# A change to a kernel

A Trainium2 kernel in raw Bass. Each change is traced through the code before it is run; then its result is given, and at the end why.

## The inputs

From the reference program:

~~~python
D_MODEL = 1024
BATCH = 1
SEQ = 512
DEPTH = 2
N_MIXERS = 2
N_HEADS = 16
A_LATENT = 128
A_VHEAD = 64
IDX_HEADS = 8
IDX_DIM = 64
TOPK_MAX = 256
Q_BLOCK = 128
B_KV_HEADS = 2
B_HEAD_DIM = 64
WINDOW = 128
D_FF = ((8 * D_MODEL + 3 * 256 - 1) // (3 * 256)) * 256
REL_BUCKETS = 32
REL_MAX_DIST = 128
EPS = 1e-6
A_SIZES = [N_HEADS * A_LATENT, A_LATENT, IDX_HEADS * IDX_DIM, IDX_DIM, IDX_HEADS]
A_IN = sum(A_SIZES)
B_SIZES = [N_HEADS * B_HEAD_DIM, B_KV_HEADS * B_HEAD_DIM, B_KV_HEADS * B_HEAD_DIM]
B_IN = sum(B_SIZES)
N_A_LAYERS = (DEPTH + 1) // 2
N_B_LAYERS = DEPTH // 2
kernel_name = "hybrid_dsa_swa_sink_t5bias_swiglu"
_drawn_inputs = setup_inputs
def setup_inputs(seed: int = 0) -> dict:
    key = jax.random.key(seed)
    ks = jax.random.split(key, 20)
    f = jnp.float32
    def w(k, shape, fan_in):
        return jax.random.normal(k, shape, f) * (fan_in ** -0.5)
    def gain(k, shape):
        return 1.0 + 0.02 * jax.random.normal(k, shape, f)
    return {
        "x": jax.random.normal(ks[0], (BATCH, SEQ, D_MODEL), f),
        "rel_bias": 0.5 * jax.random.normal(ks[1], (REL_BUCKETS, N_HEADS), f),
        "attn_norm": gain(ks[2], (DEPTH, D_MODEL)),
        "ffn_norm": gain(ks[3], (DEPTH, D_MODEL)),
        "final_norm": gain(ks[4], (D_MODEL,)),
        "a_w_in": w(ks[5], (N_A_LAYERS, D_MODEL, A_IN), D_MODEL),
        "a_latent_norm": gain(ks[6], (N_A_LAYERS, A_LATENT)),
        "a_w_uv": w(ks[7], (N_A_LAYERS, N_HEADS, A_LATENT, A_VHEAD), A_LATENT),
        "a_w_out": w(ks[8], (N_A_LAYERS, N_HEADS * A_VHEAD, D_MODEL), N_HEADS * A_VHEAD),
        "b_w_in": w(ks[9], (N_B_LAYERS, D_MODEL, B_IN), D_MODEL),
        "b_b_in": 0.02 * jax.random.normal(ks[10], (N_B_LAYERS, B_IN), f),
        "b_sinks": 0.5 * jax.random.normal(ks[11], (N_B_LAYERS, N_HEADS), f),
        "b_w_out": w(ks[12], (N_B_LAYERS, N_HEADS * B_HEAD_DIM, D_MODEL), N_HEADS * B_HEAD_DIM),
        "b_b_out": 0.02 * jax.random.normal(ks[13], (N_B_LAYERS, D_MODEL), f),
        "ffn_w_gate_up": w(ks[14], (DEPTH, D_MODEL, 2 * D_FF), D_MODEL),
        "ffn_w_down": w(ks[15], (DEPTH, D_FF, D_MODEL), D_FF),
    }
def setup_inputs(seed=0):
    import zlib
    import numpy as np
    out = dict(_drawn_inputs(seed))
    spreads = {}
    factors = {'ffn_norm': 2.842,
     'final_norm': 8.289,
     'a_latent_norm': 6.796,
     'b_b_in': 21.914,
     'b_sinks': 31.51,
     'b_b_out': 18.451}
    for name, (base, spread) in spreads.items():
        noise = np.random.default_rng([zlib.crc32(name.encode()), seed]).standard_normal(out[name].shape)
        drawn = base * np.exp(spread * noise) if base else spread * noise
        out[name] = __import__('jax').numpy.asarray(drawn.astype(out[name].dtype))
    for name, factor in factors.items():
        out[name] = (out[name] * factor).astype(out[name].dtype)
    return out
~~~

## The kernel

This version passes the check below. Parts that the changes do not touch are left out, as marked.

~~~python
from contextlib import ExitStack
import numpy as np
import concourse.bass as bass
from concourse import mybir
F32 = mybir.dt.float32
F32R = mybir.dt.float32r
ALU = mybir.AluOpType
ACT = mybir.ActivationFunctionType
P = 128
D = 1024
T = 512
DM = D // P
NB = T // P
FF = 2816
FT = FF // P
H = 16
R = 128
DH = 64
JI = 8
# ... lines 20 to 25 left out
OFF = [0, P, 3 * P, 6 * P]
CAUSAL = 10 * P
OFFB = [0, P, 3 * P, 5 * P]
WIN = 7 * P
# ... lines 30 to 32 left out
S_A1, S_A2, S_AO, S_F0, S_D0 = 0, 3, 11, 15, 37
S_BK, S_BQ, S_BO, S_F1, S_D1, S_END = 53, 54, 58, 62, 84, 100
U_A1, U_A2, U_AO, U_F0, U_D0 = 0, 6, 22, 30, 74
U_BK, U_BQ, U_BO, U_F1, U_D1, U_END = 90, 92, 100, 108, 152, 168
SLOT = 2048
KD = FT // 2
CUT_WIDE, CUT_DOWN = (1024, 2048), (768, KD * P)
def units_through(n):
    for s0, u0, per in ((S_D1, U_D1, 1), (S_F1, U_F1, 2), (S_BO, U_BO, 2), (S_BQ, U_BQ, 2),
                        (S_BK, U_BK, 2), (S_D0, U_D0, 1), (0, 0, 2)):
        if n >= s0:
            return u0 + per * (n - s0 + 1)
# ... lines 45 to 67 left out
def trunk(nc, x_in, rel_bias, attn_norm, ffn_norm, final_norm, a_w_in, a_latent_norm, a_w_uv,
# ... lines 69 to 71 left out
    with ctx:
# ... lines 73 to 80 left out
        w_hi = sb("w_hi", [P, 2, SLOT], F32R)
        w_lo = sb("w_lo", [P, 2, SLOT], F32R)
# ... lines 83 to 104 left out
        oT_hi = sb("oT_hi", [P, DM, T], F32R, am)
        oT_lo = sb("oT_lo", [P, DM, T], F32R, am)
# ... lines 107 to 112 left out
        rsum = sb("rsum", [P, 2, NB], F32, am)
        rinv = sb("rinv", [P, 2, NB], F32, am)
# ... lines 115 to 120 left out
        qi_hi, qi_lo = oT_hi[:, 0:4, :], oT_lo[:, 0:4, :]
        ki_hi, ki_lo = oT_hi[:, 4, :], oT_lo[:, 4, :]
        kw = prob0[:, 0:T]
        c_raw = prob0[:, T:2 * T]
        prob = (prob0[:, :], raw[:, 1, 0:CAUSAL])
# ... lines 126 to 142 left out
        b_prob = sb("b_prob", [P, 2, 2, WIN], F32, bmem)
        bo_hi = sb("bo_hi", [P, DM, T], F32R, bmem)
        bo_lo = sb("bo_lo", [P, DM, T], F32R, bmem)
# ... lines 146 to 151 left out
        b_rsum = sb("b_rsum", [P, 2, 2, NB], F32, bmem)
        b_sinkp = sb("b_sinkp", [P, 2, 2, NB], F32, bmem)
        b_rinv = sb("b_rinv", [P, 2, 2, NB], F32, bmem)
# ... lines 155 to 169 left out
        ps = ctx.enter_context(nc.psum_tensor("ps", [P, 8, T], F32))
# ... lines 171 to 177 left out
        hi_done, lo_done = sem("hi_done"), sem("lo_done")
        unit_done = sem("unit_done")
# ... lines 180 to 183 left out
        x_new = sem("x_new")
        sq_done = sem("sq_done")
        ss_done = sem("ss_done")
        xhi_done, xlo_done = sem("xhi_done"), sem("xlo_done")
# ... lines 188 to 207 left out
        neg_done = sem("neg_done")
        exp_done = sem("exp_done")
        rinv_done, nrm_done = sem("rinv_done"), sem("nrm_done")
# ... lines 211 to 213 left out
        oTh_done, oTl_done = sem("oTh_done"), sem("oTl_done")
# ... lines 215 to 220 left out
        bqh_done, bql_done, bbias_done, blg_done, bneg_done, bexp_done = (
            sem(n) for n in ("bqh_done", "bql_done", "bbias_done", "blg_done", "bneg_done", "bexp_done"))
        bsinkp_done, bsink2_done, brs_done, brinv_done, bnrm_done = (
            sem(n) for n in ("bsinkp_done", "bsink2_done", "brs_done", "brinv_done", "bnrm_done"))
        bpt_done, bpth_done, bptl_done, bo_done, boh_done, bol_done = (
            sem(n) for n in ("bpt_done", "bpth_done", "bptl_done", "bo_done", "boh_done", "bol_done"))
# ... lines 227 to 230 left out
        def pieces(buf, n):
            if S_BQ <= n < S_BO:
# ... lines 233 to 241 left out
        def _(sp):
            def slab(n, it, src):
                for dst, s in src(n % 2):
                    if n >= 2:
                        sp.wait_ge(lo_done, 2 * (n - 1) + 4 * it)
# ... lines 247 to 268 left out
            def feed_forward(layer, s_gu, s_d):
                w = w_gate_up[layer]
                with sp.Fori(0, FT // 2) as i:
                    for v in range(2):
                        slab(s_gu + v, i, two_halves(w, (2 * i + v) * P, (2 * i + v) * P + FF))
                with sp.Fori(0, DM) as m:
# ... lines 275 to 288 left out
            with sp.Fori(0, 4) as i:
# ... lines 290 to 303 left out
            for n in range(S_AO, S_AO + 2):
                slab(n, 0, wide(a_w_out[0], (n - S_AO) * 256))
            toep_in(2, 0)
            toep_in(3, 1)
            with sp.Fori(2, H // 2) as i:
# ... lines 309 to 314 left out
            for n in range(S_AO + 2, S_F0):
                slab(n, 0, wide(a_w_out[0], (n - S_AO) * 256))
            feed_forward(0, S_F0, S_D0)
            slab(S_BK, 0, wide(b_w_in[0], H * DH))
            sp.wait_ge(unit_done, U_BK)
            sp.dma_start(sink[:, :], b_sinks[0:1, :].broadcast_to([P, H])).then_inc(sink_in, 16)
            for n in range(S_BQ, S_BO):
# ... lines 322 to 330 left out
            def bo_slab(n):
                v = raw[:, n % 2, :].rearrange("p (k n) -> p k n", k=DM)
                c0 = (n - S_BO) * 256
                for a in range(2):
                    sp.wait_ge(lo_done, 2 * (n - 1))
# ... lines 336 to 340 left out
            bo_slab(S_BO)
# ... lines 342 to 344 left out
            bo_slab(S_BO + 1)
            pair_in(5)
            pair_in(6)
            bo_slab(S_BO + 2)
            pair_in(7)
            bo_slab(S_BO + 3)
# ... lines 351 to 356 left out
        def _(pool):
            def split_lo(n, it=0):
                for half in range(2):
                    pool.wait_ge(hi_done, 2 * n + half + 1 + 4 * it)
                    nc.gpsimd.tensor_tensor(pieces(w_lo, n)[half], pieces(raw, n)[half],
                                            pieces(w_hi, n)[half].bitcast(F32), ALU.subtract)\
                        .then_inc(lo_done, 1)
# ... lines 364 to 373 left out
            for i in range(1, NB):
                d = OFF[i] - P + i * P
# ... lines 376 to 379 left out
            with pool.Fori(0, 3) as i:
                for v in range(2):
                    split_lo(S_A2 + 2 + v, i)
            split_lo(S_AO)
            def head(hh, it=0):
                h, par = hh + 2 * it, hh % 2
                if hh < H:
# ... lines 387 to 391 left out
                    for i in range(NB):
                        n = (i + 1) * P
                        mask = causal if i == 0 else work[:, OFF[i] - P:OFF[i] - P + n]
# ... lines 395 to 400 left out
                        if hh > 0:
                            pool.wait_ge(neg_done, 4 * h - 3 + i)
                        nc.gpsimd.tensor_tensor(bm[:, OFF[i]:OFF[i] + n], toep[:, par, T - n:T], mask, ALU.add)\
                            .then_inc(bias_done, 1)
                if hh >= 3:
                    c0, p1 = (1 - par) * DH, 1 - par
                    pool.wait_ge(uvh_done, h - 2)
                    nc.gpsimd.tensor_tensor(uv_lo[:, p1, c0:c0 + DH], uv_raw[:, p1, :],
                                            uv_hi[:, p1, c0:c0 + DH].bitcast(F32), ALU.subtract)\
                        .then_inc(uvl_done, 1)
            for hh in range(4):
                head(hh)
                if hh == 1:
                    split_lo(S_AO + 1)
            with pool.Fori(0, (H - 4) // 2) as i:
# ... lines 416 to 419 left out
            for n in range(S_AO + 2, S_F0 + 2):
                split_lo(n)
            def feed_forward(s_gu, s_d):
                with pool.Fori(0, (FT - 2) // 2) as i:
# ... lines 424 to 427 left out
                with pool.Fori(0, (2 * DM - 2) // 2) as i:
# ... lines 429 to 433 left out
            pool.wait_ge(unit_done, U_BK)
# ... lines 435 to 437 left out
            for j in range(DM):
# ... lines 439 to 442 left out
                for a in range(2):
                    if j >= 2:
                        pool.wait_ge(bneg_done, 8 * (j - 1))
                    pool.wait_ge(btoep_full[par], 32 * (j // 2 + 1))
                    nc.gpsimd.tensor_tensor(b_bm[:, par, a, :], b_toep[:, par, a, :], window, ALU.add)\
# ... lines 448 to 450 left out
            for n in range(S_BO + 2, S_F1 + 2):
# ... lines 452 to 454 left out
        def _(pe):
            def mm3(dst, wh, wl, xh, xl, start, stop, **kw):
                nc.tensor.matmul(dst, wh, xh, start=start, stop=False, **kw)
                nc.tensor.matmul(dst, wh, xl, start=False, stop=False, **kw)
                return nc.tensor.matmul(dst, wl, xh, start=False, stop=stop, **kw)
            def tile(dst, n, it, col, ncol, rhs_hi, rhs_lo, k0=0, nk=DM, start=True, stop=True):
                second = (CUT_DOWN if nk == KD else CUT_WIDE)[0] // ncol
                if S_BQ <= n < S_BO:
                    second = 1
                for k in range(nk):
                    if col == 0 and k in (0, second):
                        pe.wait_ge(lo_done, 2 * n + 1 + (k > 0 or second == 1) + 4 * it)
                    c = k * ncol + col
                    last = mm3(dst, w_hi[:, n % 2, c:c + P], w_lo[:, n % 2, c:c + P],
                               rhs_hi(k0 + k), rhs_lo(k0 + k), start and k == 0, stop and k == nk - 1)
                last.then_inc(unit_done, 1)
            def first_tiles(dst, n, e):
                for k in range(DM):
                    if k in (0, CUT_WIDE[0] // 256):
                        pe.wait_ge(lo_done, 2 * n + 1 + (k > 0))
                    pe.wait_ge(xlo_done, DM * e + k + 1)
                    for u in range(2):
                        c = k * 256 + u * P
                        last = mm3(dst[u], w_hi[:, n % 2, c:c + P], w_lo[:, n % 2, c:c + P],
                                   xh(k), xl(k), k == 0, k == DM - 1)
                        if k == DM - 1:
                            last.then_inc(unit_done, 1)
# ... lines 482 to 494 left out
            for m in range(DM):
                if m == 0:
                    pe.wait_ge(x_in_s, 16 * NB)
                if m >= 4:
                    pe.wait_ge(x_new, m - 3)
                for t in range(NB):
                    last = nc.tensor.transpose(ps[:, m % 4, t * P:(t + 1) * P],
                                               x_tok[:, t, m * P:(m + 1) * P], ident)
                last.then_inc(x_tr, 1)
            pe.wait_ge(x_new, DM)
# ... lines 505 to 511 left out
            for i in range(1, NB):
                last = nc.tensor.transpose(ps[:, 7, i * JI:(i + 1) * JI], kw[DH:DH + JI, i * P:(i + 1) * P],
                                           ident[DH:DH + JI, DH:DH + JI])
            last.then_inc(w_tr, 1)
# ... lines 516 to 520 left out
            for i in range(1, NB):
# ... lines 522 to 524 left out
                pe.wait_ge(lo_done, 2 * n + 2)
                for j in range(JI):
# ... lines 527 to 529 left out
                    r = slice(DH * (j % 2), DH * (j % 2) + DH)
                    mm3(ps[:, d % 4, 0:(i + 1) * P], qi_hi[r, j // 2, i * P:(i + 1) * P],
                        qi_lo[r, j // 2, i * P:(i + 1) * P], ki_hi[r, 0:(i + 1) * P],
                        ki_lo[r, 0:(i + 1) * P], True, True).then_inc(dots, 1)
                    c = j * 256 + (h % 2) * P
                    last = mm3(ps[:, 4 + h % 2, :], w_hi[:, n % 2, c:c + P], w_lo[:, n % 2, c:c + P],
                               xh(j), xl(j), j == 0, j == DM - 1)
                last.then_inc(unit_done, 1)
            pe.wait_ge(csq_done, 1)
            nc.tensor.matmul(ps[:, 6, :], ones[:, :], sq[:, 0, :], start=True, stop=True).then_inc(css_sum, 1)
            pe.wait_ge(qa_done, 4)
            tile(ps[:, 5, :], S_A2 + 1, 0, P, 256, xh, xl)
            with pe.Fori(0, 3) as i:
                for v in range(4):
                    pe.wait_ge(qa_done, 4 * i + v + 5)
                    tile(ps[:, 4 + v % 2, :], S_A2 + 2 + v // 2, i, (v % 2) * P, 256, xh, xl)
            pe.wait_ge(cn_done, 1)
            for s in range(NB):
                last = nc.tensor.transpose(ps[:, 7, s * P:(s + 1) * P], c_nrm[:, s * P:(s + 1) * P], ident)
# ... lines 549 to 554 stand in the diff
                    h = k - 2
                    pe.wait_ge(nrm_done, h + 1)
                    for s in range(NB):
                        b, c0 = ((3, 0), (4, 0), (5, 0), (5, 2 * P))[s]
                        if s < 3 and kk >= 3:
                            pe.wait_ge(ptl_done, 3 * h - 2 + s)
                        for i in range(s, NB):
                            last = nc.tensor.transpose(ps[:, b, c0 + (i - s) * P:c0 + (i - s + 1) * P],
                                                       prob[par][:, OFF[i] + s * P:OFF[i] + (s + 1) * P], ident)
                        if s != 2:
                            last.then_inc(pt_done, 1)
                if kk < H:
                    pe.wait_ge(ql_done, k + 1)
                    for b, rows in enumerate(((0, 1), (2,), (3,))):
                        if kk >= 1:
                            pe.wait_ge(neg_done, 4 * k - 2 + b)
                        for i in rows:
                            c0 = P if i == 1 else 0
                            n = (i + 1) * P
                            last = mm3(ps[:, b, c0:c0 + n], q_hi[:, par, i * P:(i + 1) * P],
                                       q_lo[:, par, i * P:(i + 1) * P], cT_hi[:, 0:n], cT_lo[:, 0:n],
                                       True, True)
                        last.then_inc(lg_done, 1)
                if 2 <= kk < H + 2:
                    h = k - 2
                    for s in range(NB):
# ... lines 581 to 585 left out
                            pe.wait_ge(ol_done, h)
                        c0 = (0, 4, 7, 9)[s] * P
                        n = (NB - s) * P
                        last = mm3(ps[:, 6, s * P:T], c_hi[:, s, :], c_lo[:, s, :],
                                   pt_hi[:, par, c0:c0 + n], pt_lo[:, par, c0:c0 + n], s == 0, s == NB - 1)
                    last.then_inc(o_done, 1)
                if 3 <= kk < H + 3:
                    h, p1 = k - 3, 1 - par
                    pe.wait_ge(ol_done, h + 1)
                    pe.wait_ge(uvl_done, h + 1)
                    if p1 == 0 and kk >= 5:
                        pe.wait_ge(oTl_done, (kk - 3) // 2 + it)
                    mm3(ps[:, 7, :], uv_hi[:, p1, :], uv_lo[:, p1, :], o_hi[:, p1, :], o_lo[:, p1, :],
                        p1 == 0, p1 == 1).then_inc(uv_done, 1)
            for kk in range(4):
                step(kk)
            with pe.Fori(0, 5) as i:
                step(4, i)
# ... lines 604 to 616 stand in the diff
                        if j >= 2:
                            pe.wait_ge((gate_done, up_done)[v], FT * layer + j - 1 + 2 * it)
                        tile(ps[:, 2 * (j % 2) + v, :], s_gu + j, it, v * P, 256, xh, xl)
                first_tiles((ps[:, 0, :], ps[:, 1, :]), s_gu, e)
                norm_sum(e)
                ff_tile(1)
                with pe.Fori(0, (FT - 2) // 2) as i:
                    ff_tile(2, i)
                    ff_tile(3, i)
                with pe.Fori(0, DM // 2) as i:
                    for v in range(2):
                        pe.wait_ge(x_new, DM * (e + 1) + v - 1 + 2 * i)
                        for c in range(2):
                            pe.wait_ge(al_done, FT * layer + KD * (c + 1))
# ... lines 631 to 637 stand in the diff
            for u in range(2):
                tile(ps[:, 2 + u, :], S_BQ, 0, u * P, 256, xh, xl)
            pe.wait_ge(kvb_done, 2)
            for s in range(NB):
                last = nc.tensor.transpose(ps[:, 7, s * P:(s + 1) * P], kv[:, 1, s * P:(s + 1) * P], ident)
            last.then_inc(v_tr, 1)
            def b_project(u, half):
                if half == 0:
                    pe.wait_ge(bqr_done, u)
                    pe.wait_ge(lo_done, 2 * (S_BQ + u // 2) + 2)
                n = S_BQ + u // 2
                for k in range(4 * half, 4 * half + 4):
                    c = k * 256 + (u % 2) * P
                    last = mm3(ps[:, 4, :], w_hi[:, n % 2, c:c + P], w_lo[:, n % 2, c:c + P],
                               xh(k), xl(k), k == 0, k == DM - 1)
                if half == 1:
# ... lines 654 to 659 stand in the diff
                    for s in (2 * b, 2 * b + 1):
                        c0 = (s % 2) * 2 * P
                        own = OFFB[s] + (P if s else 0)
                        last = nc.tensor.transpose(ps[:, 5 + b, c0:c0 + P], b_prob[:, par, a, own:own + P], ident)
                        if s < NB - 1:
                            nxt = OFFB[s + 1]
                            last = nc.tensor.transpose(ps[:, 5 + b, c0 + P:c0 + 2 * P],
                                                       b_prob[:, par, a, nxt:nxt + P], ident)
                    last.then_inc(bpt_done, 1)
            for half in range(2):
                b_project(2, half)
            pe.wait_ge(bkl_done, 1)
            pe.wait_ge(bqr_done, 2)
            def b_step(k):
# ... lines 674 to 680 stand in the diff
                        b_turn(h2, 1, k)
                    if k < DM:
                        if a == 0:
                            pe.wait_ge(bql_done, k + 1)
                        r = slice(a * DH, (a + 1) * DH)
                        for b in range(2):
                            if k >= 1:
                                pe.wait_ge(bneg_done, 8 * (k - 1) + 4 * a + 2 * b + 2)
                            for i in (2 * b, 2 * b + 1):
                                n = P if i == 0 else 2 * P
                                c0 = (0, P, 0, 2 * P)[i]
                                k0 = max(i - 1, 0) * P
                                last = mm3(ps[:, 2 * a + b, c0:c0 + n], bq_hi[r, par, i * P:(i + 1) * P],
# ... lines 694 to 701 stand in the diff
                            if s % 2 == 0:
                                pe.wait_ge(bptl_done, 4 * h2 + 2 * a + s // 2 + 1)
                            if a == 0 and s == 0 and k == 2:
                                pe.wait_ge(vl_done, 2)
                            if a == 0 and s == 0 and k >= 3:
                                pe.wait_ge(bol_done, h2)
                            n = 2 * P if s < NB - 1 else P
                            last = mm3(ps[:, 7, s * P:s * P + n], v_hi[:, a, s, :], v_lo[:, a, s, :],
                                       bpt_hi[:, a, s * 2 * P:s * 2 * P + n], bpt_lo[:, a, s * 2 * P:s * 2 * P + n],
                                       a == 0 and s == 0, a == 1 and s == NB - 1, skip_group_check=True)
# ... lines 712 to 718 stand in the diff
                for g in range(2):
                    b = 2 * (t % 2) + g
                    if t >= 2:
                        pe.wait_ge(ytok_done, 2 * (t - 2) + g + 1)
                    for m in range(4 * g, 4 * g + 4):
                        if t == 0:
                            pe.wait_ge(y_done, m + 1)
                        last = nc.tensor.transpose(ps[:, b, (m % 4) * P:(m % 4 + 1) * P],
                                                   y_t[:, m, t * P:(t + 1) * P], ident)
                    last.then_inc(y_tr, 1)
        @block.scalar
        def _(act):
            def split_hi(n, it=0, after=0):
                for half in range(2):
                    if half == 0:
                        act.wait_ge(raw_full[n % 2], 32 * (n // 2 + 1) + 32 * it)
                        if n >= 2:
                            act.wait_ge(unit_done, after)
                    nc.scalar.copy(pieces(w_hi, n)[half], pieces(raw, n)[half]).then_inc(hi_done, 1)
            def split_after(m, it=0):
                split_hi(m + 2, it, units_through(m) + (1 if is_down(m) else 2) * 2 * it)
            def new_x(e, m, par, gain=None):
# ... lines 741 to 744 left out
                act.wait_ge(x_new, n0)
# ... lines 746 to 782 left out
            for u in range(2):
                act.wait_ge(unit_done, u + 3)
                nc.scalar.copy(qi_hi[:, u, :], ps[:, 2 + u, :]).then_inc(qi_h, 1)
            split_after(1)
            for u in range(2):
                act.wait_ge(unit_done, u + 5)
# ... lines 789 to 811 left out
            with act.Fori(0, 3) as i:
# ... lines 813 to 831 left out
            def step(kk, it=0):
# ... lines 833 to 842 left out
                if kk < H:
                    for i in range(NB):
                        n = (i + 1) * P
                        act.wait_ge(neg_done, 4 * k + i + 1)
                        nc.scalar.activation(prob[par][:, OFF[i]:OFF[i] + n], prob[par][:, OFF[i]:OFF[i] + n],
                                             ACT.Exp, bias=low[:, par, i:i + 1], scale=-1.0,
                                             accum_out=rsum[:, par, i:i + 1]).then_inc(exp_done, 1)
# ... lines 850 to 854 left out
                if 3 <= kk < H + 3 and par == 0:
# ... lines 856 to 858 left out
                    nc.scalar.copy(oT_hi[:, (kk - 4) // 2 + it, :], ps[:, 7, :]).then_inc(oTh_done, 1)
# ... lines 860 to 862 left out
            with act.Fori(0, 5) as i:
# ... lines 864 to 867 left out
            def out_proj(s0, e):
                with act.Fori(0, 2) as i:
                    for v in range(2):
                        split_after(s0 + v, i)
                        for u in range(2):
                            new_x(e, 2 * v + u + 4 * i, u, GAIN[e])
            def feed_forward(layer, e, s_gu, s_d):
# ... lines 875 to 885 left out
                with act.Fori(0, (FT - 2) // 2) as i:
# ... lines 887 to 895 left out
                with act.Fori(0, (DM - 2) // 2) as i:
# ... lines 897 to 900 left out
            out_proj(S_AO, 1)
# ... lines 902 to 925 left out
            act.wait_ge(v_tr, 1)
            act.wait_ge(pad_done, 2)
            for a in range(2):
                nc.scalar.copy(v_hi[:, a, :, a * DH:(a + 1) * DH],
                               ps[:, 7, :].rearrange("p (s c) -> p s c", s=NB)[:, :, a * DH:(a + 1) * DH])\
                    .then_inc(vh_done, 1)
            split_after(S_BQ)
            b_bias(2)
            def b_step(k):
                par = k % 2
                if 1 <= k < DM - 1:
                    b_q(k + 1)
                for a in range(2):
                    if 2 <= k < DM + 2:
                        h2 = k - 2
                        for b, n in enumerate((4 * P, 3 * P)):
                            act.wait_ge(bpt_done, 4 * h2 + 2 * a + b + 1)
                            if k >= 3:
# ... lines 944 to 949 stand in the diff
                            at = b_prob[:, par, a, OFFB[i]:OFFB[i] + n]
                            act.wait_ge(bneg_done, 8 * k + 4 * a + i + 1)
                            nc.scalar.activation(at, at, ACT.Exp, bias=b_low[:, par, a, i:i + 1], scale=-1.0,
                                                 accum_out=b_rsum[:, par, a, i:i + 1]).then_inc(bexp_done, 1)
                        nc.scalar.activation(b_sinkp[:, par, a, :], b_low[:, par, a, :], ACT.Exp,
                                             bias=sink2[:, par, a:a + 1]).then_inc(bsinkp_done, 1)
                if 2 <= k < DM + 2:
                    act.wait_ge(bo_done, k - 1)
                    nc.scalar.copy(bo_hi[:, k - 2, :], ps[:, 7, :]).then_inc(boh_done, 1)
                if k + 3 < DM:
                    if k % 2 == 0:
                        split_after(S_BQ + 1 + k // 2)
                    b_bias(k + 3)
            for k in range(DM + 2):
                b_step(k)
            out_proj(S_BO, 3)
            feed_forward(1, 3, S_F1, S_D1)
            norm(4)
# ... lines 968 to 972 left out
        def _(dve):
            def lo_part(dst, src, hi, done):
                nc.vector.tensor_tensor(dst, src, hi, ALU.subtract).then_inc(done, 1)
            def new_x(e, m, par, gain=None):
                c = DM * e + m
                if gain is not None:
                    dve.wait_ge(xhi_done, c + 1)
                    nc.vector.scalar_tensor_tensor(xs_lo[:, bass.ds(m * T, T)], x[:, m, :],
                                                   params[:, bass.ds(gain + m, 1)],
                                                   xs_hi[:, bass.ds(m * T, T)].bitcast(F32),
                                                   ALU.mult, ALU.subtract).then_inc(xlo_done, 1)
# ... lines 984 to 986 left out
                nc.vector.tensor_tensor(ss[:, :], ss[:, :], sq[:, par, :], ALU.add).then_inc(ss_done, 1)
            def norm(e):
                dve.wait_ge(std_done, e + 1)
                nc.vector.reciprocal(rstd[:, :], std[:, :]).then_inc(rstd_done, 1)
# ... lines 991 to 993 left out
            nc.vector.memset(rsum[:, :, :], 0.0).then_inc(qa_done, 2)
# ... lines 995 to 1002 left out
            for m in range(DM + 1):
                if m < DM:
                    dve.wait_ge(x_tr, m + 1)
                    nc.vector.tensor_copy(x[:, m, :], ps[:, m % 4, :]).then_inc(x_new, 1)
# ... lines 1007 to 1009 left out
            dve.wait_ge(unit_done, 1)
            nc.vector.tensor_tensor(kw[0:DH, :], ps[0:DH, 0, :], rstd[0:DH, :], ALU.mult).then_inc(kw_done, 1)
            nc.vector.tensor_copy(kw[DH:DH + JI, :], ps[DH:DH + JI, 0, :]).then_inc(kw_done, 1)
            dve.wait_ge(unit_done, 2)
            nc.vector.tensor_tensor(c_raw, ps[:, 1, :], rstd[:, :], ALU.mult).then_inc(craw_done, 1)
# ... lines 1015 to 1022 left out
            def q_scale(h, bank):
                dve.wait_ge(unit_done, U_A2 + 1 + h)
                nc.vector.scalar_tensor_tensor(q_all[:, h, :], ps[:, bank, :], -float(R) ** -0.5, rstd[:, :],
                                               ALU.mult, ALU.mult).then_inc(qa_done, 1)
            def topk_round(r):
                for i in range(1, NB):
# ... lines 1029 to 1031 left out
                    nc.vector.max(top8[:, i - 1, :], work[:, OFF[i] - P:OFF[i] - P + (i + 1) * P])\
                        .then_inc(topk, 1)
                for i in range(1, NB):
                    row = work[:, OFF[i] - P:OFF[i] - P + (i + 1) * P]
# ... lines 1036 to 1043 left out
            for i in range(1, NB):
                n = (i + 1) * P
                row = work[:, OFF[i] - P:OFF[i] - P + n]
                for j in range(JI):
# ... lines 1048 to 1051 left out
                    nc.vector.scalar_tensor_tensor(row, relu[:, d % 4, 0:n], w_col[:, i - 1, j:j + 1], row,
                                                   ALU.mult, ALU.add).then_inc(acc_done, 1)
                q_scale(i - 1, 4 + (i - 1) % 2)
            dve.wait_ge(cstd_done, 1)
            nc.vector.reciprocal(std[:, :], std[:, :]).then_inc(crstd_done, 1)
            dve.wait_ge(crstd_done, 1)
            nc.vector.scalar_tensor_tensor(c_nrm, c_raw, params[:, G_LAT:G_LAT + 1], std[:, :],
                                           ALU.mult, ALU.mult).then_inc(cn_done, 1)
            dve.wait_ge(cT_h, 1)
            lo_part(cT_lo[:, :], c_nrm, cT_hi[:, :].bitcast(F32), cT_l)
            topk_round(0)
            q_scale(3, 5)
            with dve.Fori(0, 3) as it:
                for v in range(4):
                    topk_round(5 * it + v + 1)
                    if v == 3:
                        topk_round(5 * it + v + 2)
                    q_scale(4 * it + v + 4, 4 + v % 2)
            dve.wait_ge(topk, 6 * TOPK // 8 + 1)
            for i in range(1, NB):
                row = work[:, OFF[i] - P:OFF[i] - P + (i + 1) * P]
                nc.vector.tensor_scalar(row, row, TAKEN / 2, BIG, ALU.is_ge, ALU.mult).then_inc(mask_done, 1)
            dve.wait_ge(c_h, 1)
            lo_part(c_lo[:, :, :].rearrange("p a b -> p (a b)"), ps[:, 7, :],
# ... lines 1076 to 1081 stand in the diff
                        dve.wait_ge(pth_done, 3 * h + b + 1)
                        lo_part(pt_lo[:, par, c0:c0 + n], ps[:, 3 + b, 0:n],
                                pt_hi[:, par, c0:c0 + n].bitcast(F32), ptl_done)
                if kk < H:
                    for i in range(NB):
                        n = (i + 1) * P
                        b, c0 = ((0, 0), (0, P), (1, 0), (2, 0))[i]
                        n0 = held(dve, 3 * k + b + 1)
                        n1 = held(dve, 4 * k + i + 1)
                        dve.wait_ge(mask_done, 3)
                        dve.wait_ge(lg_done, n0)
                        dve.wait_ge(bias_done, n1)
                        nc.vector.tensor_tensor_reduce(
# ... lines 1095 to 1111 stand in the diff
                if 3 <= kk < H + 3 and par == 0:
                    m = (kk - 4) // 2 + it
                    dve.wait_ge(oTh_done, m + 1)
                    lo_part(oT_lo[:, m, :], ps[:, 7, :], oT_hi[:, m, :].bitcast(F32), oTl_done)
            for kk in range(4):
                step(kk)
            with dve.Fori(0, 5) as i:
                step(4, i)
                step(5, i)
            for kk in range(14, H + 3):
                step(kk)
            def out_proj(u0, e, bias):
                with dve.Fori(0, 2) as i:
                    for v in range(4):
# ... lines 1126 to 1135 stand in the diff
            def feed_forward(layer, e, u_gu, u_d):
                norm(e)
                def ff_tile(v, it):
                    t = FT * layer + v + 2 * it
                    b = 2 * v
                    dve.wait_ge(unit_done, u_gu + 2 * v + 1 + 4 * it)
                    if not (layer == 0 and isinstance(t, int) and t == 0):
                        dve.wait_ge(silu_done, t)
                    nc.vector.tensor_tensor(gate[:, :], ps[:, b, :], rstd[:, :], ALU.mult).then_inc(gate_done, 1)
                    dve.wait_ge(unit_done, u_gu + 2 * v + 2 + 4 * it)
                    nc.vector.tensor_tensor(up[:, :], ps[:, b + 1, :], rstd[:, :], ALU.mult).then_inc(up_done, 1)
                    dve.wait_ge(silu_done, t + 1)
                    dve.wait_ge(up_done, t + 1)
                    nc.vector.tensor_tensor(glu[:, v, :], silu[:, :], up[:, :], ALU.mult).then_inc(glu_done, 1)
                    dve.wait_ge(ah_done, t + 1)
                    nc.vector.tensor_tensor(act_lo[:, v + 2 * it, :], glu[:, v, :],
                                            act_hi[:, v + 2 * it, :].bitcast(F32), ALU.subtract)\
                        .then_inc(al_done, 1)
                ff_tile(0, 0)
                ff_tile(1, 0)
                with dve.Fori(1, FT // 2) as i:
                    ff_tile(0, i)
                    ff_tile(1, i)
                with dve.Fori(0, DM // 2) as i:
                    for v in range(2):
                        m = v + 2 * i
                        dve.wait_ge(unit_done, u_d + 2 + 2 * m)
                        nc.vector.tensor_tensor(x[:, m, :], ps[:, 4 + v, :], x[:, m, :], ALU.add)\
                            .then_inc(x_new, 1)
                        new_x(e + 1, m, v, GAIN[e + 1] if e + 1 < 4 else None)
            out_proj(U_AO, 1, None)
            feed_forward(0, 1, U_F0, U_D0)
            norm(2)
            for a in range(2):
                dve.wait_ge(unit_done, U_BK + 1 + a)
                nc.vector.tensor_tensor(bq_raw[:, a, :], ps[:, a, :], rstd[:, :], ALU.mult).then_inc(kvr_done, 1)
            nc.vector.tensor_scalar(nq_bias[:, :], params[:, B_IN:B_IN + DM], -float(DH) ** -0.5, None, ALU.mult)\
                .then_inc(nqb_done, 1)
            dve.wait_ge(sink_in, 16)
            nc.vector.tensor_scalar(nsink[:, :], sink[:, :], -1.0, None, ALU.mult).then_inc(sink_done, 1)
# ... lines 1176 to 1178 left out
            def b_scale(u):
                dve.wait_ge(unit_done, U_BQ + 1 + u)
# ... lines 1181 to 1184 left out
                nc.vector.scalar_tensor_tensor(bq_raw[:, u % 2, :], ps[:, 2 + u if u < 2 else 4, :],
                                               -float(DH) ** -0.5, rstd[:, :], ALU.mult, ALU.mult)\
                    .then_inc(bqr_done, 1)
            b_scale(0)
            b_scale(1)
            dve.wait_ge(vh_done, 2)
            for a in range(2):
                lo_part(v_lo[:, a, :, a * DH:(a + 1) * DH],
                        ps[:, 7, :].rearrange("p (s c) -> p s c", s=NB)[:, :, a * DH:(a + 1) * DH],
                        v_hi[:, a, :, a * DH:(a + 1) * DH].bitcast(F32), vl_done)
            b_scale(2)
            def b_step(k):
                par = k % 2
                if k < DM:
                    if k == 0:
                        dve.wait_ge(sink_done, 1)
                    for a in range(2):
                        j = k + a * (H // 2)
                        if k >= 2:
                            dve.wait_ge(bsinkp_done, 2 * (k - 1))
                        for two, one in ((sink2, sink), (nsink2, nsink)):
# ... lines 1206 to 1211 stand in the diff
                            c0 = b * 4 * P
                            dve.wait_ge(bpth_done, 4 * h2 + 2 * a + b + 1)
                            lo_part(bpt_lo[:, a, c0:c0 + n], ps[:, 5 + b, 0:n],
                                    bpt_hi[:, a, c0:c0 + n].bitcast(F32), bptl_done)
                    if k < DM:
                        for i in range(NB):
                            n = P if i == 0 else 2 * P
                            c0 = (0, P, 0, 2 * P)[i]
                            dve.wait_ge(blg_done, 4 * k + 2 * a + i // 2 + 1)
                            dve.wait_ge(bbias_done, 2 * k + a + 1)
                            dve.wait_ge(bsink2_done, 4 * k + 4)
                            nc.vector.tensor_tensor_reduce(
                                out=b_prob[:, par, a, OFFB[i]:OFFB[i] + n], in0=ps[:, 2 * a + i // 2, c0:c0 + n],
# ... lines 1225 to 1246 stand in the diff
                    dve.wait_ge(boh_done, k - 1)
                    lo_part(bo_lo[:, k - 2, :], ps[:, 7, :], bo_hi[:, k - 2, :].bitcast(F32), bol_done)
            for k in range(DM + 2):
                b_step(k)
            out_proj(U_BO, 3, B_OUT)
            feed_forward(1, 3, U_F1, U_D1)
            norm(4)
            for m in range(DM):
                nc.vector.scalar_tensor_tensor(y_t[:, m, :], x[:, m, :], params[:, G_FINAL + m:G_FINAL + m + 1],
                                               rstd[:, :], ALU.mult, ALU.mult).then_inc(y_done, 1)
            for t in range(NB):
                dve.wait_ge(y_tr, 2 * t + 1)
                if t:
                    dve.wait_ge(ytok_done, 2 * t)
                nc.vector.tensor_copy(y_tok[:, t, 0:4 * P], ps[:, 2 * (t % 2), :]).then_inc(ytok_done, 1)
_INS = ['x', 'rel_bias', 'attn_norm', 'ffn_norm', 'final_norm', 'a_w_in', 'a_latent_norm', 'a_w_uv',
        'a_w_out', 'b_w_in', 'b_b_in', 'b_sinks', 'b_w_out', 'b_b_out', 'ffn_w_gate_up', 'ffn_w_down']
def kernel(**inputs):
# ... lines 1265 to 1280 left out
~~~

## The check

Each version is built for the chip and then run in the instruction-level simulator with its race detector on. The run must end, and the outputs must be finite and agree with the reference within bounds. A version can fail by a data race, a semaphore race, a deadlock, NaN or inf, wrong values, a read of memory that it has not written, or a refusal by the build. The simulator fills memory that was never written with NaN and refuses most reads of bytes that still belong to an earlier tile. The race detector takes semaphore waits and drains, with what follows from them, as order. Queue order serves between TensorE's matmuls and transposes, except in the row-tile case below; on another engine it does not order a compute instruction's write after an earlier compute instruction's read, whatever the distance. It also counts as data races, when nothing orders them, two engines on one PSUM bank and 32-partition quadrant, reads included; two matmuls from different row tiles of one tiling mode into one bank and quadrant; and two Pool instructions in which different Q7 cores both read or both write the same 16 partitions, the cores being counted from each operand's start partition. A wait on an engine's compute instruction covers its earlier compute instructions. Most reads of SBUF or PSUM bytes last written under another tensor's name are refused, padding included.

## Change 1, to the kernel above

~~~diff
--- before.py
+++ after.py
@@ -549,6 +549,22 @@
             last.then_inc(c_tr, 1)
             pe.wait_ge(cT_l, 1)
             pe.wait_ge(qa_done, H + 2)
+            def out_first(s0, hi, lo, done, ks):
+                for k in ks:
+                    pe.wait_ge(done, k + 1)
+                    pe.wait_ge(lo_done, 2 * s0 + 2)
+                    for u in range(2):
+                        c = k * 256 + u * P
+                        last = mm3(ps[:, u, :], w_hi[:, s0 % 2, c:c + P], w_lo[:, s0 % 2, c:c + P],
+                                   hi[:, k, :], lo[:, k, :], k == 0, k == DM - 1)
+                        if k == DM - 1:
+                            last.then_inc(unit_done, 1)
+            def out_rest(s0, e, hi, lo):
+                for m in range(2, DM):
+                    if m >= 4:
+                        pe.wait_ge(x_new, DM * e + m - 3)
+                    tile(ps[:, m % 4, :], s0 + m // 2, 0, (m % 2) * P, 256,
+                         lambda k: hi[:, k, :], lambda k: lo[:, k, :])
             def step(kk, it=0):
                 k, par = kk + 2 * it, kk % 2
                 if 2 <= kk < H + 2:
@@ -604,13 +620,12 @@
                 step(5, i)
             for kk in range(14, H + 3):
                 step(kk)
-            def out_proj(s0, e, hi, lo, done):
-                pe.wait_ge(done, DM)
-                with pe.Fori(0, 2) as i:
-                    for v in range(4):
-                        pe.wait_ge(x_new, DM * e + v - 1 + 4 * i)
-                        tile(ps[:, 4 + v % 2, :], s0 + v // 2, i, (v % 2) * P, 256,
-                             lambda k: hi[:, k, :], lambda k: lo[:, k, :])
+                if kk == H:
+                    pe.wait_ge(neg_done, 4 * H)
+                    out_first(S_AO, oT_hi, oT_lo, oTl_done, range(0, 3))
+                if kk == H + 1:
+                    out_first(S_AO, oT_hi, oT_lo, oTl_done, range(3, 6))
+            out_first(S_AO, oT_hi, oT_lo, oTl_done, range(6, DM))
             def feed_forward(layer, e, s_gu, s_d):
                 def ff_tile(j, it=0):
                     for v in range(2):
@@ -631,7 +646,7 @@
                             tile(ps[:, 4 + v, :], s_d + 2 * v + c, 2 * i, 0, P,
                                  lambda k: act_hi[:, k, :], lambda k: act_lo[:, k, :],
                                  k0=c * KD, nk=KD, start=c == 0, stop=c == 1)
-            out_proj(S_AO, 1, oT_hi, oT_lo, oTl_done)
+            out_rest(S_AO, 1, oT_hi, oT_lo)
             feed_forward(0, 1, S_F0, S_D0)
             first_tiles((ps[:, 0, :], ps[:, 1, :]), S_BK, 2)
             norm_sum(2)
@@ -654,6 +669,7 @@
                     last.then_inc(unit_done, 1)
             def b_turn(h2, a, k):
                 par = k % 2
+                pe.wait_ge(bnrm_done, 2 * h2 + a + 1)
                 for b in range(2):
                     if k >= 3 or a == 1:
                         pe.wait_ge(bptl_done, 4 * h2 + 2 * a - 1 + b)
@@ -674,7 +690,6 @@
                 par = k % 2
                 if 2 <= k < DM + 2:
                     h2 = k - 2
-                    pe.wait_ge(bnrm_done, h2 + 1)
                     b_turn(h2, 0, k)
                 for a in range(2):
                     if a == 1 and 2 <= k < DM + 2:
@@ -694,8 +709,9 @@
                                            bq_lo[r, par, i * P:(i + 1) * P], bk_hi[r, k0:k0 + n],
                                            bk_lo[r, k0:k0 + n], True, True)
                             last.then_inc(blg_done, 1)
-                    if k + 3 < DM:
-                        b_project(k + 3, a)
+                if k + 3 < DM:
+                    for half in range(2):
+                        b_project(k + 3, half)
                 if 2 <= k < DM + 2:
                     for a in range(2):
                         for s in range(NB):
@@ -712,7 +728,11 @@
                     last.then_inc(bo_done, 1)
             for k in range(DM + 2):
                 b_step(k)
-            out_proj(S_BO, 3, bo_hi, bo_lo, bol_done)
+                if k == DM:
+                    pe.wait_ge(bneg_done, 8 * DM)
+                    out_first(S_BO, bo_hi, bo_lo, bol_done, range(0, 6))
+            out_first(S_BO, bo_hi, bo_lo, bol_done, range(6, DM))
+            out_rest(S_BO, 3, bo_hi, bo_lo)
             feed_forward(1, 3, S_F1, S_D1)
             norm_sum(4)
             for t in range(NB):
@@ -944,6 +964,7 @@
                                 act.wait_ge(bo_done, h2)
                             nc.scalar.copy(bpt_hi[:, a, b * 4 * P:b * 4 * P + n], ps[:, 5 + b, 0:n])\
                                 .then_inc(bpth_done, 1)
+                for a in range(2):
                     if k < DM:
                         for i in range(NB):
                             n = P if i == 0 else 2 * P
@@ -1076,6 +1097,17 @@
                     c_hi[:, :, :].rearrange("p a b -> p (a b)").bitcast(F32), c_l)
             def step(kk, it=0):
                 k, par = kk + 2 * it, kk % 2
+                if 1 <= kk < H + 1:
+                    p1 = 1 - par
+                    dve.wait_ge(exp_done, 4 * k)
+                    nc.vector.reciprocal(rinv[:, p1, :], rsum[:, p1, :]).then_inc(rinv_done, 1)
+                    for i in range(NB):
+                        n = (i + 1) * P
+                        if i == 0:
+                            dve.wait_ge(rinv_done, k)
+                        at = prob[p1][:, OFF[i]:OFF[i] + n]
+                        last = nc.vector.tensor_scalar(at, at, rinv[:, p1, i:i + 1], None, ALU.mult)
+                    last.then_inc(nrm_done, 1)
                 if 2 <= kk < H + 2:
                     h = k - 2
                     for b, (c0, n) in enumerate(((0, 4 * P), (4 * P, 3 * P), (7 * P, 3 * P))):
@@ -1095,17 +1127,6 @@
                             out=prob[par][:, OFF[i]:OFF[i] + n], in0=ps[:, b, c0:c0 + n],
                             in1=bm[:, OFF[i]:OFF[i] + n], scale=1.0, scalar=3e38, op0=ALU.add, op1=ALU.min,
                             accum_out=low[:, par, i:i + 1]).then_inc(neg_done, 1)
-                if 1 <= kk < H + 1:
-                    h, p1 = k - 1, 1 - par
-                    dve.wait_ge(exp_done, 4 * k)
-                    nc.vector.reciprocal(rinv[:, p1, :], rsum[:, p1, :]).then_inc(rinv_done, 1)
-                    for i in range(NB):
-                        n = (i + 1) * P
-                        if i == 0:
-                            dve.wait_ge(rinv_done, k)
-                        at = prob[p1][:, OFF[i]:OFF[i] + n]
-                        last = nc.vector.tensor_scalar(at, at, rinv[:, p1, i:i + 1], None, ALU.mult)
-                    last.then_inc(nrm_done, 1)
                 if 2 <= kk < H + 2:
                     dve.wait_ge(oh_done, k - 1)
                     lo_part(o_lo[:, par, :], ps[:, 6, :], o_hi[:, par, :].bitcast(F32), ol_done)
@@ -1126,10 +1147,10 @@
                         m = v + 4 * i
                         dve.wait_ge(unit_done, u0 + 1 + m)
                         if bias is None:
-                            nc.vector.tensor_tensor(x[:, m, :], ps[:, 4 + v % 2, :], x[:, m, :], ALU.add)\
+                            nc.vector.tensor_tensor(x[:, m, :], ps[:, v, :], x[:, m, :], ALU.add)\
                                 .then_inc(x_new, 1)
                         else:
-                            nc.vector.scalar_tensor_tensor(x[:, m, :], ps[:, 4 + v % 2, :],
+                            nc.vector.scalar_tensor_tensor(x[:, m, :], ps[:, v, :],
                                                            params[:, bass.ds(bias + m, 1)], x[:, m, :],
                                                            ALU.add, ALU.add).then_inc(x_new, 1)
                         new_x(e, m, v % 2, GAIN[e])
@@ -1206,6 +1227,20 @@
                             nc.vector.tensor_copy(two[:, par, a:a + 1], one[:, bass.ds(j, 1)])\
                                 .then_inc(bsink2_done, 1)
                 for a in range(2):
+                    if 1 <= k < DM + 1:
+                        p1 = 1 - par
+                        dve.wait_ge(bsinkp_done, 2 * k - 1 + a)
+                        nc.vector.tensor_tensor(b_rsum[:, p1, a, :], b_rsum[:, p1, a, :], b_sinkp[:, p1, a, :],
+                                                ALU.add).then_inc(brs_done, 1)
+                        dve.wait_ge(brs_done, 2 * k - 1 + a)
+                        nc.vector.reciprocal(b_rinv[:, p1, a, :], b_rsum[:, p1, a, :]).then_inc(brinv_done, 1)
+                        for i in range(NB):
+                            n = P if i == 0 else 2 * P
+                            if i == 0:
+                                dve.wait_ge(brinv_done, 2 * k - 1 + a)
+                            at = b_prob[:, p1, a, OFFB[i]:OFFB[i] + n]
+                            last = nc.vector.tensor_scalar(at, at, b_rinv[:, p1, a, i:i + 1], None, ALU.mult)
+                        last.then_inc(bnrm_done, 1)
                     if 2 <= k < DM + 2:
                         h2 = k - 2
                         for b, n in enumerate((4 * P, 3 * P)):
@@ -1225,22 +1260,6 @@
                                 in1=b_bm[:, par, a, 2 * P - n:2 * P], scale=1.0, scalar=nsink2[:, par, a:a + 1],
                                 op0=ALU.add, op1=ALU.min, accum_out=b_low[:, par, a, i:i + 1])\
                                 .then_inc(bneg_done, 1)
-                if 1 <= k < DM + 1:
-                    p1 = 1 - par
-                    dve.wait_ge(bexp_done, 8 * k)
-                    dve.wait_ge(bsinkp_done, 2 * k)
-                    nc.vector.tensor_tensor(b_rsum[:, p1, :, :], b_rsum[:, p1, :, :], b_sinkp[:, p1, :, :], ALU.add)\
-                        .then_inc(brs_done, 1)
-                    dve.wait_ge(brs_done, k)
-                    nc.vector.reciprocal(b_rinv[:, p1, :, :], b_rsum[:, p1, :, :]).then_inc(brinv_done, 1)
-                    for a in range(2):
-                        for i in range(NB):
-                            n = P if i == 0 else 2 * P
-                            if a == 0 and i == 0:
-                                dve.wait_ge(brinv_done, k)
-                            at = b_prob[:, p1, a, OFFB[i]:OFFB[i] + n]
-                            last = nc.vector.tensor_scalar(at, at, b_rinv[:, p1, a, i:i + 1], None, ALU.mult)
-                    last.then_inc(bnrm_done, 1)
                 if k + 3 < DM:
                     b_scale(k + 3)
                 if 2 <= k < DM + 2:
~~~

### Trace

1. The hunks in order.
- PE gains `out_first` and `out_rest`: banks 0 and 1 for m=0,1, then bank `m % 4` for m=2..7, with waits on oTl/bol_done, `lo_done` and `x_new`, and increments of `unit_done`.
- The PE `out_proj` (banks 4 and 5) goes. `out_first(S_AO…)` is spread over kk=16, kk=17 and after the loop.
- `out_proj(S_AO…)` becomes `out_rest(S_AO, 1, …)`.
- `b_turn` waits `bnrm_done` 2*h2+a+1; the per-step wait `h2+1` goes.
- `b_project` moves after both logit halves.
- The tail of the B layer uses `out_first`/`out_rest` with S_BO.
- ACT `b_step` splits into two `a` loops.
- DVE moves the A-head normalisation to the start of `step`, reads `ps[:, v, :]` in `out_proj`, and moves the B normalisation per `a` ahead of the lo parts.

2. Is the early A out-projection legal in banks 0 and 1? At kk=16 PE waits `neg_done` 64, so every logit row in banks 0..2 of heads 0..15 has been read by DVE. Steps 17 and 18 of PE write banks 3,4,5,6,7 only, since logits need `kk < H`. Each of the two open groups has its own bank, so `k == 0` as start clears no partial sum of the other.

3. Inputs of `out_first(S_AO)`. For k=0..2 it waits `oTl_done` 1..3, posted in DVE steps 4, 6, 8. For k=3..5 it needs up to 6, posted in step 14. For k=6,7 it needs 7 and 8, from steps 16 and 18; PE has issued its step 18 by then, so there is no cycle. `lo_done` 2*11+2=24 is slab 11, split by Pool before its heads. `unit_done` gets 23 and 24, as DVE's `u0 + 1 + m` with u0=22 expects.

4. Weight slots. ACT's `split_after(S_AO)` writes slab 13 into slot 1 after unit 24, the last reader of slab 11 in slot 1. Later units come in order m=2..7, with slab `s0 + m // 2` and `lo_done` 2n+1, 2n+2. These are the numbers the old loop formed through `it`.

5. `out_rest` within itself: m=4 into bank 0 waits x_new 8+1=9, DVE's read of m=0. m=5 waits 10, m=6 waits 11, m=7 waits 12 (m=3). Bank 3 for m=2,3: its last transposes, of head 15, were read by DVE's lo part before `oTl_done` 8. Each reuse inside the projection is covered. DVE reads `ps[:, v, :]` with m=v+4i, so bank m%4 matches.

6. What comes next on PE in banks 0..3? `feed_forward(0, 1, …)` starts with `first_tiles((ps[:, 0, :], ps[:, 1, :]), s_gu, e)` with e=1. At k=0 it waits `lo_done` 2*15+1=31 and `xlo_done` 8*1+0+1=9, then issues start=True matmuls into bank 0 and bank 1. The last users of those banks are now m=4 and m=5, read by DVE's `tensor_tensor(x[:, m, :], ps[:, v, :], …)`, which posts x_new 13 and 14. Formerly these results lay in banks 4 and 5, so no such wait was needed.

7. Does a wait order those DVE reads before the write?
- `xlo_done` 9 is the lo part of m=0, issued by DVE before the m=4 read. `xlo_done` 13 is waited only at k=4, and 14 at k=5.
- The last `x_new` wait on PE is 12, at m=7, which covers m=3 only.
- `lo_done` 31 implies hi_done 31, hence ACT's `split_hi(15)`, at i=1, v=0 of its `out_proj`. That precedes ACT's `new_x` for m=4; the ones before it are m=0..3, which reach x_new 12. Its own wait is unit_done 24+4=28, which is PE's own m=5 result and says nothing of a DVE read.
- SP's load of slab 15 waits on `lo_done` of an earlier slab; Pool's split follows ACT's. Neither reaches x_new 13.
So bank 0 at k=0..3 is written with no order after DVE's read of m=4, and bank 1 at k=0..4 with none after the read of m=5. It is the same bank and all four quadrants, with TensorE writing and VectorE reading. The Trainium skill's PSUM page calls for semaphore guards by bank and quadrant for this pair.

8. Banks 2 and 3 at the same seam: `ff_tile(1)` comes after all of `first_tiles`, which has waited xlo_done 16, so the reads of m=6,7 are behind it. That seam closes.

9. The moved A normalisation. DVE step k waits exp_done 4k, given by ACT's step k-1 out of neg_done of DVE step k-1, so no cycle. PE waits nrm_done k-1 for head k-2, which is posted in DVE step k-1. `rinv[:, p1]` is rewritten after exp_done 4k, whose exp waited a neg issued after the reads of head k-3. `rsum` is written by ACT for head k only after neg of head k, which follows the reciprocal of head k-2.

10. B normalisation. The removed wait is `bexp_done` 8k. The new wait, bsinkp_done 2k-1+a, is ACT's instruction after the four exps of that `a`, and a wait covers earlier ones. `brs_done` and `brinv_done` now rise once per `a`: 2k-1+a matches (k=1: 1 and 2). `bnrm_done` for (h2,a) is number 2*h2+a+1, matching `b_turn`.

11. Cycle check for a middle trip, k=4. PE turn (2,0) needs bnrm 5, from DVE step 3. ACT copies (2,0), DVE makes its lo part, PE writes logits (4,0), then turn (2,1) needs bnrm 6, also step 3, and bptl 9 and 10 of (2,0). ACT then copies (2,1) before the exps, and DVE's neg (4,0) needs no exp of step 4. It moves on. `b_project(7, …)` waits bqr_done 7, posted at the end of DVE step 3.

12. B tail: `bneg_done` 64 at k=8 guards banks 0..3; bol_done 6 comes from DVE step 7. `out_rest(S_BO, 3)` then meets `first_tiles` of the second feed-forward with xlo_done 25 against needed x_new 29 and 30: the same hole again.

13. The head and normalisation moves hold by their counts. The first fault met is the layer-0 seam between `out_rest` and `first_tiles`. It is a missing order on every schedule, even if DVE would usually have read the banks in time. The forecast is a data race on PSUM bank 0 (then 1) between PE's first feed-forward matmuls and DVE's read of output tiles 4 and 5.

Verdict before the run: it fails with a data race (chance of passing: 5 in 100).

### Result

The version failed with a data race.

~~~text
PsumBankConflict: PSUM bank conflict (core 0): PE WRITE(ps) and the earlier DVE READ(ps) both use PSUM bank 0, partitions 0-31, and nothing orders them: the earlier instruction is DVE instruction #476 and engine PE is only synchronized with DVE instructions through #473.
Prior Instruction I-6264 : DVE TensorTensor out=[dt.float32@x_set:R[DVE_tmp_6269][[4096, 128], [1, 512]]] in=[dt.float32@ps_set:[[4096, 128], [1, 512]], dt.float32@x_set:R[DVE_tmp_6269][[4096, 128], [1, 512]]] op=AluOpType.add  update:S[x_new]++1
Current Instruction I-2093 :  PE Matmult wait:S[xlo_done]>=9 out=[dt.float32@ps_set:[[4096, 128], [1, 512]]] in=[dt.float32r@xs_hi_set:[[4096, 128], [1, 512]], dt.float32r@w_hi_set+2048:[[4096, 128], [1, 128]]] start_tensor_calc=True stop_tensor_calc=False tile_size=(128, 128) tile_position=(0, 0) 
~~~

## Trying a fix

Step 7 found this, and step 12 its layer-1 twin: PE I-2093, waiting xlo_done 9, overwrites bank 0 unordered after DVE #476 (I-6264), since PE knows DVE through #473. Before first_tiles, PE needs x_new 14 and 30, which DM * e + 6 gives for e=1 and e=3.

~~~diff
--- before.py
+++ after.py
@@ -633,4 +633,5 @@
                             pe.wait_ge((gate_done, up_done)[v], FT * layer + j - 1 + 2 * it)
                         tile(ps[:, 2 * (j % 2) + v, :], s_gu + j, it, v * P, 256, xh, xl)
+                pe.wait_ge(x_new, DM * e + 6)
                 first_tiles((ps[:, 0, :], ps[:, 1, :]), s_gu, e)
                 norm_sum(e)
~~~

The sixth x_new of each out-projection follows DVE's reads of tiles 4 and 5, so both banks are free in both layers. All eight projection units are already issued by PE, and ACT needs nothing from the feed-forward to reach those tiles, so no cycle arises. Banks 2 and 3 are covered by xlo_done 16 and 32. The remaining risk is a fault in the B-layer moves that the first error hid, likely around left-out lines. Chance of passing: 86 in 100.

The patched version passed the check.

The pass confirms that the race in the message is gone and that no hidden fault showed in the simulator; the patched version was not run on a chip. The patch cures the fault in both layers. It gives up the overlap of the first feed-forward matmuls with DVE's work on tiles 4 and 5. No run tested the second feed-forward's wait or the moved normalisations alone. No other place to mend shows.

## Why change 1 failed

The deciding rule is that TensorE and VectorE on one PSUM bank and quadrant need a wait between them. It stands in the check and in the Trainium skill's PSUM page, which says that the hardware does not arbitrate: a collision raises an error and corrupts reads. A read that comes after the write would find the new sum. Before the change these results lay in banks 4 and 5, apart from `first_tiles`' banks. A chip is exposed too.

The trace in hindsight. The forecast was right. Step 7 decided it: its last `x_new` wait falls short of both reads, and the `lo_done` chain adds only PE's own m=5 result and ACT's work up to m=3. One slip is in step 5: "Bank 3 for m=2,3". m=2 uses bank 2 and only m=3 uses bank 3. Step 7's "reach x_new 12" for ACT rests partly on left-out lines of `new_x`. Step 12's second hole is real by the printed code. The message does not show it, and the patched version closes it with the same line. The pass also supports steps 9 to 11 on the moved normalisations in the simulator.

To carry over. When a phase's results move to other PSUM banks, check the next phase's first access to each bank against a wait that covers the last access there by another engine, not only the reuse inside the moved phase.
